# A change to a kernel

A Trainium2 kernel in raw Bass. Each change is traced through the code before it is run; then its result is given, and at the end why.

## The inputs

From the reference program:

~~~python
D_MODEL = 2048
BATCH = 1
SEQ = 256
DEPTH = 2
D_MIX = D_MODEL
ATTN_WIDTH = D_MIX // 2
ATTN_HEAD_DIM = 128
ATTN_HEADS = ATTN_WIDTH // ATTN_HEAD_DIM
ROPE_DIM = ATTN_HEAD_DIM // 4
ROPE_THETA = 500000.0
MOBA_BLOCK = 256
MOBA_TOPK = 3
Q_CHUNK = 16
SSD_WIDTH = D_MIX - ATTN_WIDTH
SSD_HEAD_DIM = 64
SSD_HEADS = SSD_WIDTH // SSD_HEAD_DIM
SSD_GROUPS = 2
SSD_STATE = 128
SSD_CONV = 4
SSD_CHUNK = 128
CONV_DIM = SSD_WIDTH + 2 * SSD_GROUPS * SSD_STATE
IN_DIM = 3 * ATTN_WIDTH + SSD_WIDTH + CONV_DIM + SSD_HEADS
D_FF = 4 * D_MODEL
NORM_EPS = 1e-6
kernel_name = "hymba_moba_ssd_sandwich_trunk"
_drawn_inputs = setup_inputs
def setup_inputs(seed: int = 0) -> dict:
    key = jax.random.key(seed)
    ks = jax.random.split(key, 18)
    f32 = jnp.float32
    def normal(k, shape, scale):
        return jax.random.normal(k, shape, f32) * scale
    def gain(k, shape):
        return 1.0 + 0.05 * jax.random.normal(k, shape, f32)
    x = jax.random.normal(ks[0], (BATCH, SEQ, D_MODEL), f32)
    offset = jax.random.randint(ks[1], (BATCH, 1), 0, 4096, dtype=jnp.int32)
    positions = offset + jnp.arange(SEQ, dtype=jnp.int32)[None, :]
    dt_init = jnp.exp(jax.random.uniform(ks[9], (DEPTH, SSD_HEADS), f32,
                                         math.log(1e-3), math.log(1e-1)))
    dt_bias = dt_init + jnp.log(-jnp.expm1(-dt_init))
    a_log = jnp.log(jax.random.uniform(ks[10], (DEPTH, SSD_HEADS), f32, 1.0, 16.0))
    return {
        "x": x,
        "positions": positions,
        "pre_mix_norm": gain(ks[2], (DEPTH, D_MODEL)),
        "post_mix_norm": gain(ks[3], (DEPTH, D_MODEL)),
        "pre_mlp_norm": gain(ks[4], (DEPTH, D_MODEL)),
        "post_mlp_norm": gain(ks[5], (DEPTH, D_MODEL)),
        "w_in": normal(ks[6], (DEPTH, D_MODEL, IN_DIM), D_MODEL ** -0.5),
        "conv_w": normal(ks[7], (DEPTH, SSD_CONV, CONV_DIM), SSD_CONV ** -0.5),
        "conv_b": normal(ks[8], (DEPTH, CONV_DIM), 0.01),
        "dt_bias": dt_bias,
        "a_log": a_log,
        "d_skip": gain(ks[11], (DEPTH, SSD_HEADS)),
        "attn_out_norm": gain(ks[12], (DEPTH, ATTN_WIDTH)),
        "ssd_out_norm": gain(ks[13], (DEPTH, SSD_WIDTH)),
        "w_out": normal(ks[14], (DEPTH, D_MIX, D_MODEL), D_MIX ** -0.5),
        "w_up": normal(ks[15], (DEPTH, D_MODEL, D_FF), D_MODEL ** -0.5),
        "w_down": normal(ks[16], (DEPTH, D_FF, D_MODEL), D_FF ** -0.5),
    }
def setup_inputs(seed=0):
    import zlib
    import numpy as np
    out = dict(_drawn_inputs(seed))
    spreads = {}
    factors = {'conv_b': 6.096}
    for name, (base, spread) in spreads.items():
        noise = np.random.default_rng([zlib.crc32(name.encode()), seed]).standard_normal(out[name].shape)
        drawn = base * np.exp(spread * noise) if base else spread * noise
        out[name] = __import__('jax').numpy.asarray(drawn.astype(out[name].dtype))
    for name, factor in factors.items():
        out[name] = (out[name] * factor).astype(out[name].dtype)
    return out
~~~

## The kernel

This version passes the check below. Parts that the changes do not touch are left out, as marked.

~~~python
from contextlib import ExitStack
import itertools
import numpy as np
import concourse.bass as bass
from concourse import mybir
ALU = mybir.AluOpType
ACT = mybir.ActivationFunctionType
AX = mybir.AxisListType
F32 = mybir.dt.float32
F32R = mybir.dt.float32r
I32 = mybir.dt.int32
BF16 = mybir.dt.bfloat16
P = 128
DEPTH, D, SEQ, DFF = 2, 2048, 256, 8192
TT = SEQ // P
KT = D // P
# ... lines 17 to 19 left out
SH, SP_, SG, SN, TAPS = 16, 64, 2, 128, 4
# ... lines 21 to 24 left out
RING = 4
CK = 2
CB = 512
NC = KT // CK
W = CK * CB
WARM_UP, WARM_MIX = 5, 9
# ... lines 31 to 37 stand in the diff
NB = B_MLP + QUARTERS * 2 * QB
MIX_SLOTS = B_MLP * NC
COL_Q, COL_K, COL_V, COL_Z, COL_XBC = 0, AW, 2 * AW, 3 * AW, 3 * AW + SW
COL_DT = COL_XBC + CONV
NCT = CONV // P
G_MIX, G_MLP, G_ATTN, G_SSD = 0, KT, 2 * KT, 2 * KT + AW // P
G_TAP = G_SSD + SW // P
G_BIAS = G_TAP + TAPS * NCT
NPRM = G_BIAS + NCT
# ... lines 47 to 50 left out
PE_YOFF = [57, 61]
PE_SCORE = [66 + 6 * p for p in range(4)]
PE_PT = [s + 3 for s in PE_SCORE]
# ... lines 54 to 60 stand in the diff
AD_Y = [53 + 4 * j for j in range(4)]
AD_CONV = {11: (0, 0), 12: (0, 1), 17: (1, 0), 19: (1, 1), 23: (2, 0), 27: (2, 1)}
AD_SILU = [13, 21, 28]
# ... lines 64 to 79 left out
SHIFT, ROOM = 16, 128
# ... lines 81 to 88 left out
def trunk(nc, x, positions, pre_mix_norm, post_mix_norm, pre_mlp_norm, post_mlp_norm, w_in, conv_w,
          conv_b, dt_bias, a_log, d_skip, attn_out_norm, ssd_out_norm, w_out, w_up, w_down, out):
    ctx = ExitStack()
    with ctx:
        def sb(name, shape, dt=F32):
            return ctx.enter_context(nc.sbuf_tensor(name, shape, dt))
        raw = sb("raw", [P, RING, W])
        w_hi = sb("w_hi", [P, RING, W], F32R)
        w_lo_room = sb("w_lo", [P, RING * W + ROOM], F32R)
        x_sb = sb("x_sb", [P, TT, D])
        a_both = sb("a_both", [P, KT, 2, SEQ], F32R)
        u_hi = sb("u_hi", [P, KT, SEQ], F32R)
        u_lo = sb("u_lo", [P, KT, SEQ], F32R)
        ybuf = sb("ybuf", [P, TT * D])
# ... lines 103 to 107 left out
        convr = sb("convr", [P, 2, 2, TAPS - 1 + SEQ])
# ... lines 109 to 111 left out
        ident = sb("ident", [P, P])
# ... lines 113 to 119 left out
        prm = sb("prm", [P, NPRM])
        prm_next = sb("prm_next", [P, DEPTH, NPRM])
# ... lines 122 to 136 left out
        wide = [ctx.enter_context(nc.psum_tensor(f"wide{i}", [P, 4, CB], F32)) for i in range(2)]
        acc = [[wide[0][:, 2 * i + j] for j in range(2)] for i in range(2)]
        M = [wide[1][:, i] for i in range(4)]
        down_acc = [acc[1], [M[2], M[3]]]
        a_hi, a_lo = a_both[:, :, 0], a_both[:, :, 1]
        def ring(room, first):
            return room[:, first:first + RING * W].rearrange("p (c n) -> p c n", c=RING)
        w_lo, w_lo_off = ring(w_lo_room, 0), ring(w_lo_room, SHIFT)
# ... lines 145 to 168 left out
        probs = wk[:, 0:2].rearrange("p a n -> p (a n)")
# ... lines 170 to 173 left out
        per = dict(
            hi_ready=NB * NC,
            split_done=NB * NC,
            mm_done=NB * NC,
            x_ready0=8, x_ready1=10,
            tile_turned=4, tile_hi=4, xT_first=2, xT_mm=16, xT_hi=16, xT_ready=16,
            x_ms=1, x_inv=1,
# ... lines 181 to 187 stand in the diff
            sega_hi=8, sega_ready=8, seg_mm=8, sege_ready=8, segm_ready=8, yd_mm=8, yoff_mm=2,
            y_added=4, yoff_mul=2, yoff_added=2,
            rope_swapped=8, rope_mul=8, rope_cos=8, rope_ready=8,
# ... lines 191 to 203 left out
        sem = {n: ctx.enter_context(nc.semaphore(n)) for n in per}
        raw_landed = [ctx.enter_context(nc.semaphore(f"raw_landed{s}")) for s in range(RING)]
        acc_free = [ctx.enter_context(nc.semaphore(f"acc_free{i}")) for i in range(2)]
# ... lines 207 to 211 left out
        def upto(name, l, n):
            return sem[name], l * per[name] + n
        def chunk(b, c):
# ... lines 215 to 221 stand in the diff
            return (2 if first and c < RING - 1 else 1) if off else 0
        def x_there(l, n, c, t, part=1):
            at = 2 * l + n - 1
            if at < 0:
                return (x_landed[c] if c or part else once["x_first_landed"]), 16
            if t == 0:
# ... lines 228 to 246 stand in the diff
            return sem[f"up_left{j}"], l * per["up_left0"] + 2 * pairs + 2 + n
        def down_left(l, j, pairs, n):
            return sem[f"down_left{j}"], l * per["down_left0"] + 2 * pairs + 2 + n
# ... lines 250 to 257 stand in the diff
            n = SH // SG
            return a[:, g * n:(g + 1) * n].unsqueeze(2).broadcast_to([P, n, SP_])
        def four(a):
# ... lines 261 to 269 left out
        def _(sp):
            def load(b, c, src):
                sp.wait_ge(sem["split_done"], chunk(b, c) + 1)
                sp.dma_start(raw[:, c % RING].rearrange("p (k n) -> p k n", k=CK),
                             src.rearrange("(k p) n -> p k n", p=P)).then_inc(raw_landed[c % RING], 16)
            def load_halves(b, w, l, c0, apart=SEQ):
                for c in range(NC):
                    k, c4 = divmod(c, NC // 2)
                    sp.wait_ge(sem["split_done"], chunk(b, c) + 1)
                    sp.dma_start(raw[:, c % RING].rearrange("p (k n) -> p k n", k=2 * CK),
                                 w[l, c4 * 2 * CK * P:(c4 + 1) * 2 * CK * P, bass.ds(c0 + k * apart, SEQ)]
                                 .rearrange("(k p) n -> p k n", p=P)).then_inc(raw_landed[c % RING], 16)
# ... lines 282 to 284 left out
            def load_v(b, l, i):
                n = v_cols(b)
                for c in range(NC):
                    sp.wait_ge(sem["split_done"], chunk(b, c) + 1)
                    sp.dma_start(in_slot(raw, c, 0, n),
                                 w_in[l, c * CK * P:(c + 1) * CK * P, COL_V + V_ENDS[l][i]:COL_V + V_ENDS[l][i + 1]]
                                 .rearrange("(k p) n -> p k n", p=P)).then_inc(raw_landed[c % RING], 16)
# ... lines 292 to 321 left out
            for t in range(TT):
                for c in range(4):
                    sp.wait_ge(*x_there(DEPTH, 0, c, t))
                    sp.dma_start(out[0, t * P:(t + 1) * P, c * CB:(c + 1) * CB],
                                 x_sb[:, t, c * CB:(c + 1) * CB]).then_inc(once["out_landed"], 16)
            for s in range(RING):
                sp.wait_ge(raw_landed[s], 16 * 2 * DEPTH * NB)
            sp.wait_ge(once["out_landed"], 16 * 4 * TT)
        @block.gpsimd
        def _(pool):
            step, ready = once["const_step"], once["const_ready"]
            pool.memset(ident[:], 0.0).then_inc(step, 1)
            pool.memset(sq[:], 0.0).then_inc(sem["mm_done"], RING)
            pool.memset(ysq[:], 0.0).then_inc(acc_free[0], 2)
            pool.memset(minus_half[:], -0.5).then_inc(acc_free[1], 2)
# ... lines 337 to 349 left out
            pool.memset(convr[:, :, :, 0:TAPS - 1], 0.0).then_inc(ready, 1)
# ... lines 351 to 358 left out
            for i, a in enumerate((dt_bias, a_log, d_skip)):
                pool.dma_start(row_all[:, 0:DEPTH, i], a.partition_broadcast(P)).then_inc(once["row_landed"], 16)
# ... lines 361 to 366 left out
            pool.tensor_scalar(cosT[:], tab_turn, -2.0, 1.0, ALU.mult, ALU.add).then_inc(once["table_ready"], 1)
            pool.memset(row_all[:, DEPTH], 0.0).then_inc(once["row_ready"], 1)
# ... lines 369 to 371 left out
            for l in range(DEPTH):
# ... lines 373 to 379 left out
                pool.wait_ge(sem["mm_done"], RING + chunk(l * NB, 0))
# ... lines 381 to 411 left out
                pool.wait_ge(once["prm_copied"], DEPTH)
# ... lines 413 to 420 left out
        def _(act):
# ... lines 422 to 424 left out
            act.wait_ge(sem["split_done"], RING)
            act.activation(tab_first, mx[0:ROPE, :], ACT.Sin).then_inc(once["table_sin"], 1)
            load_parameters(act, G_MLP, KT, pre_mlp_norm)
            def round_hi(b, c, up=None):
                if up is None:
                    up = b % NB >= B_MLP and (b % NB - B_MLP) % (2 * QB) < QB
                act.wait_ge(raw_landed[c % RING], (b * (NC // RING) + c // RING + 1) * 16)
                act.wait_ge(sem["mm_done"], chunk(b, c) + 1)
                if is_v(b):
                    n = v_cols(b)
                    ins = act.activation(in_slot(w_hi, c, 0, n), in_slot(raw, c, 0, n), ACT.Copy)
                    if b % NB == B_V:
                        act.wait_ge(*upto("wdt_landed", b // NB, 16))
# ... lines 438 to 444 stand in the diff
                        act.activation(w_first[:, c // 2 % 2], raw[:, c % RING, 0:P], ACT.Copy)
                act.activation(w_hi[:, c % RING], raw[:, c % RING], ACT.Copy).then_inc(sem["hi_ready"], 1)
            act.wait_ge(once["prm_first"], 1)
            act.activation(prm[:, 0:KT], M[2][:, 0:KT], ACT.Copy).then_inc(sem["prm_ready"], 1)
            for l in range(DEPTH):
# ... lines 450 to 518 left out
                    x_hi(0, 3, G_MIX)
                    act.activation(tab_last, mx[0:ROPE, :], ACT.Silu)
                for slot in range(AHEAD, MIX_SLOTS + AHEAD):
                    b, c = divmod(slot, NC)
# ... lines 523 to 529 stand in the diff
                    if slot == leaves(0):
                        act.wait_ge(*upto("diag_mm", l, 1))
                        act.activation(inv_row[:], M[0][:, 0:SEQ], ACT.Copy).then_inc(sem["inv_row_ready"], 1)
                    if slot == AD_DT:
# ... lines 534 to 556 left out
                    if slot == AD_STATE:
                        act.wait_ge(*upto("state_mm", l, 1))
                        act.activation(wk[:, 2], M[0][:], ACT.Copy)
                        act.activation(wk[:, 3], M[3][:], ACT.Copy).then_inc(sem["state_ready"], 1)
# ... lines 561 to 566 left out
                    for p in range(4):
# ... lines 568 to 578 left out
                        if slot == AD_PT[p]:
                            act.wait_ge(*upto("pt_mm", l, p + 1))
                            act.activation(probsT[:, 0:3 * P], M[1][:, 0:3 * P], ACT.Copy).then_inc(sem["pt_a"], 1)
                    for i in range(3):
                        if slot == leaves(B_V + i):
                            act.wait_ge(*through(l, B_V + i))
                            for t in range(TT):
                                act.activation(v_tok[:, t, V_ENDS[l][i]:V_ENDS[l][i + 1]],
                                               acc[side(B_V + i)][t][:, 0:v_cols(l * NB + B_V + i)], ACT.Copy,
                                               scale=st[:, X_INV, t:t + 1]).then_inc(acc_free[side(B_V + i)], 1)
                    for g in range(SG):
                        if slot == leaves(B_Z + g):
                            act.wait_ge(*through(l, B_Z + g))
                            for t in range(TT):
                                act.activation(zs[:, t, g * CB:(g + 1) * CB], acc[side(B_Z + g)][t][:], ACT.Silu,
                                               scale=st[:, X_INV, t:t + 1]).then_inc(acc_free[side(B_Z + g)], 1)
# ... lines 595 to 612 left out
                    for i in range(3):
                        if slot == leaves(B_OUT + i):
                            act.wait_ge(*through(l, B_OUT + i))
                            for t in range(TT):
                                square(acc[side(B_OUT + i)][t], ysq[:, t, i:i + 1])
                    if slot == MIX_SLOTS - 1:
                        act.wait_ge(*upto("tile_done", l, 1))
                        square(acc[side(B_MLP - 1)][0], ysq[:, 0, 3:4], D ** -0.5)
                    if slot == MIX_SLOTS - 1 + AHEAD:
                        act.wait_ge(*through(l, B_MLP - 1))
                        square(acc[side(B_MLP - 1)][1], ysq[:, 1, 3:4], D ** -0.5)
                    for i, k in itertools.product(HALVES, range(2)):
                        if slot == half_slot(i, k):
# ... lines 626 to 632 stand in the diff
                        b = l * NB + q * (2 * QB) + i * 2 + (B_MLP + j)
                        first = j == 0 and is_first(q, i)
                        for c in range(AHEAD, NC + AHEAD):
                            split = lambda: round_hi(b + c // NC, c % NC, 2 * i + j + c // NC < QB)
                            if first:
# ... lines 638 to 640 left out
                        if first:
                            assert squares[0] == SQ_X1
                            act.wait_ge(*left(l, B_MLP - 1, 2))
                            load_gain(post_mlp_norm)
                        act.wait_ge(sem["mm_done"], RING + chunk(b + 1, 0))
# ... lines 646 to 656 left out
                def down_pair(q, i):
                    for j in range(2):
# ... lines 659 to 680 left out
                        act.wait_ge(sem["mm_done"], RING + chunk(b + 1, 0))
# ... lines 682 to 693 left out
        def _(pe):
# ... lines 695 to 700 left out
            pe.transpose(M[2][:, 0:KT], probs[0:KT, 0:P], ident[0:KT, 0:KT]).then_inc(once["prm_first"], 1)
            warm(FIRST_WARM[1], M[0])
            def turn_parameters():
                pe.wait_ge(once["mix_landed"], 16)
# ... lines 705 to 711 stand in the diff
            def token_chunk(c, banks, s_hi, s_lo, tiles=range(TT), loaded=False, n=CB, order=range(NC)):
                for kk, t in itertools.product(range(CK), tiles):
                    k = c * CK + kk
                    wh, wl = (w[:, c % RING, kk * CB:kk * CB + n] for w in (w_hi, w_lo))
                    o = banks[t][:, 0:n]
                    sh, sl = (s[:, order[c] * CK + kk, t * P:(t + 1) * P] for s in (s_hi, s_lo))
                    pe.matmul(o, sh, wh, start=(k == 0 and not loaded), stop=False, skip_group_check=loaded)
                    pe.matmul(o, sh, wl, start=False, stop=False, skip_group_check=loaded)
                    ins = pe.matmul(o, sl, wh, start=False, stop=(k == KT - 1), skip_group_check=loaded)
                if TT - 1 in tiles:
# ... lines 722 to 773 stand in the diff
                    for kk in range(2 * CK):
                        kt = c4 * 2 * CK + kk
                        for m in range(2):
                            wh = w(w_hi_off, kk, m)
                            if c % 2 == 0 and (kk, m) == (2 * CK - 1, 1):
# ... lines 779 to 791 stand in the diff
                    pe.wait_ge(sem["hi_ready"], chunk(b, c) + 1)
                    high_weights()
                    take(b, c)
                    ins = low_weights()
                else:
                    take(b, c)
# ... lines 798 to 804 stand in the diff
                    take(b, c)
                    for kk in range(CK):
                        k = c * CK + kk
                        pe.wait_ge(*(hi_ready if kk else first_ready))
                        for m in range(CB // P):
                            pe.matmul(wide[j][:, m, 0:SEQ], w(w_hi_off, kk, m), a_hi[:, k], start=(k == 0), stop=False,
                                      skip_group_check=True)
                            pe.matmul(wide[j][:, m, 0:SEQ], w(w_lo_off, kk, m), a_hi[:, k], start=False, stop=False,
                                      skip_group_check=True)
                    pe.wait_ge(*lo_ready)
# ... lines 815 to 818 left out
                    ins.then_inc(sem["mm_done"], 1)
                    return
                def high_weights():
                    for kk in range(CK):
                        k = c * CK + kk
                        for m in range(CB // P):
                            last = c % 2 == 0 and (kk, m) == (CK - 1, CB // P - 1)
# ... lines 826 to 840 stand in the diff
                    high_weights()
                    take(b, c)
                    ins = low_weights()
                else:
                    take(b, c)
                    low_weights()
                    ins = high_weights()
                ins.then_inc(sem["mm_done"], 1)
            for l in range(DEPTH):
                def x_turn(n, j, tiles=range(TT)):
                    if j % 2 == 0 or tiles != range(TT) or (l, n, j) == (0, 0, 1):
                        for t in tiles:
                            pe.wait_ge(*x_there(l, n, j // 2, t, j if tiles == (1,) or (l, n) == (0, 0) else 1))
                    if j >= 4:
                        pe.wait_ge(*upto("xT_ready", l, 8 * n + j - 3))
                    if tiles == (1,):
                        pe.wait_ge(sem["tile_hi"], 2 * (2 * l + n - 1) + j + 1)
                    for kk in range(2):
                        for t in tiles:
                            k = 2 * j + kk
                            ins = pe.transpose(M[j % 4][:, kk * SEQ + t * P:kk * SEQ + (t + 1) * P],
                                               x_sb[:, t, k * P:(k + 1) * P], ident[:])
                    ins.then_inc(sem["xT_mm" if TT - 1 in tiles else "tile_turned"], 1)
# ... lines 864 to 869 left out
                def first_waits(n):
                    return (upto("xT_first", l, n + 1), upto("xT_hi", l, 8 * n + 1), upto("xT_ready", l, 8 * n + 1))
# ... lines 872 to 936 left out
                def scores(p):
# ... lines 938 to 942 left out
                    for hh in range(2):
                        q, k = qk[:, 4 * p + hh], qk[:, 4 * p + 2 + hh]
                        o = M[0][:, hh * SEQ:(hh + 1) * SEQ]
                        pe.matmul(o, q[:, P:SEQ], k, start=(hh == 0), stop=True,
                                  skip_group_check=True)
                    for hh in range(2):
                        q, k = qk[:, 4 * p + hh], qk[:, 4 * p + 2 + hh]
                        o = M[3][:, hh * P:(hh + 1) * P]
                        ins = pe.matmul(o, q[:, 0:P], k[:, 0:P], start=(hh == 0), stop=True,
                                        skip_group_check=True)
# ... lines 953 to 964 left out
                def values(p):
                    pe.wait_ge(*upto("pt_a", l, p + 1))
                    pe.wait_ge(*upto("pt_v", l, p + 1))
                    pe.wait_ge(*left(l, B_V + (1 if p < 2 else 2), 2))
# ... lines 969 to 988 left out
                def ssd_turn(j):
# ... lines 990 to 994 left out
                    for kk in range(2):
                        for t in range(TT):
                            k = 2 * j + kk
                            ins = pe.transpose(M[SSDT_BANK[j]][:, kk * SEQ + t * P:kk * SEQ + (t + 1) * P],
                                               ys[:, t, k * P:(k + 1) * P], ident[:])
                    ins.then_inc(sem["ssdT_mm"], 1)
                if l:
                    first_turns(0, WARM_MIX, acc[0][0])
                else:
                    x_turn(0, 0)
# ... lines 1005 to 1031 stand in the diff
                        token_chunk(c, acc[side(b)], a_hi, a_lo,
                                    n=CB if b >= B_Z else v_cols(l * NB + b) + (SH if b == B_V else 0))
                    else:
                        last_half = slot >= MIX_SLOTS - NC // 2
                        token_chunk(c, acc[side(b)], u_hi, u_lo, (0,) if last_half else range(TT), order=OUT_ORDER)
# ... lines 1037 to 1043 left out
                    if (l, slot) == (0, NC - 1):
                        pe.wait_ge(once["prm_rest"], 1)
                        pe.wait_ge(once["prm_copied"], DEPTH)
# ... lines 1047 to 1073 left out
                def up_pair(q, i):
                    for j in range(2):
                        first = j == 0 and is_first(q, i)
                        if first:
                            first_turns(1, WARM_UP, M[3])
                            pe.wait_ge(*left(l, B_OUT + 2, 2))
                            pe.wait_ge(*left(l, B_OUT + 3, 2))
                        pe.wait_ge(*up_left(l, j, q * (QB // 2) + i, 0))
                        pe.wait_ge(*down_left(l, j, q * (QB // 2), 0))
                        for c in range(NC):
# ... lines 1084 to 1087 left out
                            wide_chunk(c, j, b, *(first_waits(1) if hi_first else ()))
# ... lines 1089 to 1116 left out
        def _(dve):
            dve.memset(mx[:], 0.0).then_inc(sem["split_done"], RING)
# ... lines 1119 to 1127 left out
                dve.wait_ge(sem["hi_ready"], chunk(b, c) + 1)
# ... lines 1129 to 1138 left out
                    dve.wait_ge(sem["mm_done"], chunk(b, c) + 2)
# ... lines 1140 to 1162 left out
            for l in range(DEPTH):
# ... lines 1164 to 1204 left out
                def update_x(lay, n, c, t):
                    if c == 0:
                        dve.wait_ge(*upto("y_inv", lay, 2 * n + t + 1))
                    dve.wait_ge(*(left(lay, B_OUT + c, t + 1) if not n else upto("y_gained", lay, 2 * c + t + 1) if c < 3
# ... lines 1209 to 1211 left out
                    for i in range(pieces):
                        cols = slice(c * CB + i * n_cols, c * CB + (i + 1) * n_cols)
                        src = wk[:, 1 + t] if n and c == 3 else y[:, t, cols]
                        dve.scalar_tensor_tensor(x_sb[:, t, cols], src, st[:, Y_INV, t:t + 1], x_sb[:, t, cols],
                                                 ALU.mult, ALU.add).then_inc(sem[f"x_ready{t}"], 1)
# ... lines 1217 to 1239 left out
                def dt_inputs():
                    dve.wait_ge(*through(l, B_V))
# ... lines 1242 to 1258 left out
                def dt_ends():
# ... lines 1260 to 1266 left out
                    dve.tensor_copy(adt_hi[:], dts[:, A_DT]).then_inc(sem["adt_hi_ready"], 1)
                    dve.wait_ge(*upto("adt_hi_ready", l, 1))
                    dve.tensor_tensor(adt_lo[:], dts[:, A_DT], adt_hi[:].bitcast(F32), ALU.subtract)\
# ... lines 1270 to 1276 stand in the diff
                            n = n0 + 2 * (TAPS - 1 - tap) + m
                            src = convr[:, k, m, tap:tap + SEQ]
                            wt = prm[:, G_TAP + tap * NCT + ct:G_TAP + tap * NCT + ct + 1]
                            if tap == TAPS - 1:
                                ins = dve.tensor_scalar(xbcT[:, ct], src, wt, prm[:, G_BIAS + ct:G_BIAS + ct + 1],
# ... lines 1282 to 1287 left out
                def two(a):
                    return a.rearrange("p (m s) -> p m s", m=2)
                inv_two = inv_row[:].unsqueeze(1).broadcast_to([P, 2, SEQ])
# ... lines 1291 to 1299 left out
                for slot in range(AHEAD, MIX_SLOTS + AHEAD):
                    b, c = divmod(slot, NC)
                    if slot in AD_ROPE:
                        r = AD_ROPE.index(slot)
                        dve.wait_ge(*upto("half_scaled", l, half(B_QK + r // 2, r % 2)))
                        if r:
                            dve.wait_ge(*upto("rope_ready", l, r))
                    if slot < MIX_SLOTS - 1 + AHEAD:
                        norm_turn(0, slot, G_MIX, lambda: split_lo(l * NB + b, c))
                    if (l, slot) == (0, PRM_SLOT + AHEAD + 1):
# ... lines 1310 to 1316 stand in the diff
                    if slot == AD_DIAG:
                        dve.wait_ge(*upto("x_inv", l, 1))
                        for t in range(TT):
# ... lines 1320 to 1330 stand in the diff
                        dt_inputs()
                    if slot == AD_DT + 1:
                        dt_series()
# ... lines 1334 to 1360 left out
                    for j in range(4):
                        if slot == AD_Y[j]:
# ... lines 1363 to 1366 left out
                            dve.tensor_tensor(ysg, ysg, M[3 * g][:], ALU.add).then_inc(sem["y_added"], 1)
                            if t:
# ... lines 1369 to 1374 left out
                                dve.tensor_tensor(ysg, ysg, wk[:, 2 + g], ALU.add).then_inc(sem["yoff_added"], 1)
                    for r in range(8):
# ... lines 1377 to 1384 left out
                        if slot == AD_ROPE[r] + 1:
# ... lines 1386 to 1388 left out
                            dve.tensor_tensor(rot, rot, rope_t, ALU.add).then_inc(sem["rope_ready"], 1)
                    for p in range(4):
                        if slot == AD_SOFT[p]:
# ... lines 1392 to 1395 left out
                            late, early = two(M[0][:])[:, :, P:SEQ], two(M[3][:, 0:2 * P])
# ... lines 1397 to 1421 left out
                    for g in range(SG):
                        ms, inv = (S0_MS, S0_INV) if g == 0 else (S1_MS, S1_INV)
                        if slot == leaves(B_Z + g):
                            dve.wait_ge(*left(l, B_Z + g, 2))
# ... lines 1426 to 1440 left out
                    def y_gain(i, t):
                        cols = slice(i * CB, (i + 1) * CB)
                        dve.tensor_tensor(y[:, t, cols], acc[side(B_OUT + i)][t][:], zg[:, cols], ALU.mult)\
                            .then_inc(acc_free[side(B_OUT + i)], 1)
# ... lines 1445 to 1460 left out
                    if slot == MIX_SLOTS - 1 + AHEAD:
                        dve.wait_ge(*through(l, B_MLP - 1))
# ... lines 1463 to 1469 left out
                        if slot == AD_ATTNT[j]:
                            to_lo("attnT", j + 1, j, ATTNT_BANK[j], G_ATTN)
                    for i, k in itertools.product(HALVES, range(2)):
# ... lines 1473 to 1479 stand in the diff
                    for j in range(2):
                        b = l * NB + q * (2 * QB) + i * 2 + (B_MLP + j)
                        first = j == 0 and is_first(q, i)
                        for c in range(AHEAD, NC + AHEAD):
                            place = B_MLP + 2 * i + j + c // NC
# ... lines 1485 to 1520 left out
                def down_pair(q, i):
                    for j in range(2):
# ... lines 1523 to 1527 left out
                        def down_add(t):
                            yp = y[:, t, n * CB:(n + 1) * CB]
                            dve.tensor_tensor(yp, yp, down_acc[j][t], ALU.add).then_inc(sem[f"down_left{j}"], 1)
# ... lines 1531 to 1537 left out
                        if not last or n < QB - 1:
# ... lines 1539 to 1542 left out
                            dve.wait_ge(sem["mm_done"], RING + chunk(b + 1, 0))
# ... lines 1544 to 1568 left out
                        dve.wait_ge(sem["mm_done"], RING + chunk(b + 1, 0))
# ... lines 1570 to 1601 left out
~~~

## The check

Each version is built for the chip and then run in the instruction-level simulator with its race detector on. The run must end, and the outputs must be finite and agree with the reference within bounds. A version can fail by a data race, a semaphore race, a deadlock, NaN or inf, wrong values, a read of memory that it has not written, or a refusal by the build. The simulator fills memory that was never written with NaN and refuses most reads of bytes that still belong to an earlier tile.

## Change 1, to the kernel above

~~~diff
--- before.py
+++ after.py
@@ -31,7 +31,7 @@
 FIRST_WARM = (3, 2, 5)
 AHEAD = 3
 B_XBC, B_V, B_QK, B_Z, B_OUT, B_MLP = 0, 3, 6, 10, 12, 16
-HALVES = [1, 2, 6, 7, 8, 9]
+HALVES = [0, 1, 2, 6, 7, 8, 9]
 V_ENDS = [[0, 336, 680, 1024], [0, 336, 680, 1024]]
 QUARTERS = 4
 QB = DFF // QUARTERS // CB
@@ -54,7 +54,7 @@
 PE_PV = [72, 78, 84, 89]
 PE_ATTNT = [93, 94, 95, 96]
 PE_SSDT = [91, 93, 98, 99]
-PRM_SLOT = 2
+PRM_SLOT = 4
 AD_DIAG, AD_DT, AD_DECAY, AD_XDT, AD_CB, AD_STATE = 8, 34, 40, 41, 33, 47
 AD_XTOK = [25, 25, 27, 27]
 AD_SEG = [47 + 2 * i for i in range(8)]
@@ -181,7 +181,7 @@
             diag_ready=1, diag_mm=1, inv_row_ready=1,
             prm_ready=1, wdt_landed=16,
             dt_abs=1, dt_exp=1, row_exp=1, adt_hi_ready=1, adt_ready=1, decay_mm=1, decay_ready=1,
-            right_half=12, half_scaled=12,
+            right_half=14, half_scaled=14,
             conv_step=48, silu_ready=3,
             xtok_mm=4, xtok_ready=4, skip_done=4, xdt_ready=4, xdd_ready=2,
             btok_mm=1, btok_ready=1, cb_mm=1, cbm_ready=1, state_mm=1, state_ready=1,
@@ -215,7 +215,7 @@
             return b * NC + c
         def shifted(place, c):
             if place < B_MLP:
-                off, first = place in HALVES, place in (1, B_QK)
+                off, first = place in HALVES, place in (0, B_QK)
             else:
                 place = (place - B_MLP) % (2 * QB)
                 off, first = place < QB, place == 0
@@ -228,19 +228,19 @@
                 return sem["x_ready0"], 4 * at + c + 1
             return sem["x_ready1"], 5 * at + (c + 2 if c else part + 1)
         def half_through(l, b, k):
-            return sem["mm_done"], RING + chunk(l * NB + b, 0) + NC // 2 * (k + 1)
+            return sem["mm_done"], RING + chunk(l * NB + b, 0) + (NC // 2 * (k + 1) if b else NC)
         def half_left(l, b, k):
-            return acc_free[1 - k], l * PER_ACC + 2 + (2 * b + 2 * k if b < B_V else 8 + 2 * (b - B_QK + 1))
+            return acc_free[1 - k], l * PER_ACC[1 - k] + 2 + 2 * (b + 1 if b < B_V else b - B_QK + 5 - k)
         def half(b, k):
             return 2 * HALVES.index(b) + k + 1
         def half_slot(b, k):
-            return NC * b + NC // 2 * (k + 1) + AHEAD - 1
+            return NC * b + (NC // 2 * (k + 1) if b else NC) + AHEAD - 1
         def through(l, b):
             return sem["mm_done"], RING + chunk(l * NB + b + 1, 0)
-        PER_ACC = 22
+        PER_ACC = [22, 24]
         def left(l, b, n):
-            before = {B_XBC: 0, B_V: 4, B_V + 1: 6, B_V + 2: 6}[b] if b < B_QK else 16 + 2 * ((b - B_Z) // 2)
-            return acc_free[side(b)], l * PER_ACC + before + 2 + n
+            before = {B_V: 6, B_V + 1: 6, B_V + 2: 8}[b] if b < B_QK else 16 + 2 * side(b) + 2 * ((b - B_Z) // 2)
+            return acc_free[side(b)], l * PER_ACC[side(b)] + before + 2 + n
         def side(b):
             return (b + (b >= B_Z)) % 2
         def up_left(l, j, pairs, n):
@@ -250,8 +250,8 @@
         def half_home(b, k):
             r = (b - B_QK) * 2 + k
             return convr[:, k, :, TAPS - 1:] if b < B_V else qk[:, 2 * r:2 * r + 2]
-        def pair(i):
-            return wide[0][:, 2 * i:2 * i + 2]
+        def half_banks(b, k):
+            return wide[1][:, 2:4] if (b, k) == (1, 0) else wide[0][:, 2 - 2 * k:4 - 2 * k]
         def heads8(a, t, g):
             return a[:, t, g * CB:(g + 1) * CB].rearrange("p (h n) -> p h n", h=SH // SG)
         def per_head(a, g):
@@ -438,7 +438,7 @@
                         ins = act.activation(in_slot(w_hi, c, n, SH), wdt[:, c * CK:(c + 1) * CK], ACT.Copy)
                     ins.then_inc(sem["hi_ready"], 1)
                     return
-                if up or type(b) is int and b % NB in HALVES:
+                if up or type(b) is int and b % NB in HALVES and (b % NB, c) != (0, 0):
                     if c % 2 == 0:
                         act.activation(w_last[:, c // 2 % 2], raw[:, c % RING, W - P:W], ACT.Copy)
                     else:
@@ -523,7 +523,7 @@
                     norm_turn(0, slot, G_MIX, lambda: round_hi(l * NB + b, c))
                     if (l, slot) == (0, PRM_SLOT + AHEAD + 1):
                         act.wait_ge(once["prm_mm"], DEPTH)
-                        act.activation(prm[:, KT:NPRM], acc[1][0][:, KT:NPRM], ACT.Copy)\
+                        act.activation(prm[:, KT:NPRM], M[0][:, KT:NPRM], ACT.Copy)\
                             .then_inc(once["prm_rest"], 1)
                     if (l, slot) == (0, AD_DIAG):
                         act.wait_ge(once["prm_rest"], 1)
@@ -626,7 +626,7 @@
                             act.wait_ge(*half_through(l, i, k))
                             if i in (B_XBC + 1, B_XBC + 2):
                                 act.wait_ge(*upto("conv_step", l, 16 * (i - 1) + 8 * (k + 1)))
-                            act.activation(half_home(i, k), pair(1 - k)[:, :, SEQ:2 * SEQ], ACT.Copy)\
+                            act.activation(half_home(i, k), half_banks(i, k)[:, :, SEQ:2 * SEQ], ACT.Copy)\
                                 .then_inc(sem["right_half"], 1)
                 def up_pair(q, i):
                     for j in range(2):
@@ -705,7 +705,7 @@
                 pe.wait_ge(once["prm_landed"], 16 * 3)
                 pe.wait_ge(once["out_norms_landed"], 16 * 2)
                 for l in range(DEPTH):
-                    pe.transpose(acc[1][l][:, 0:NPRM], probs[0:NPRM, l * P:(l + 1) * P], ident[0:NPRM, 0:NPRM])\
+                    pe.transpose(M[0][:, l * P:l * P + NPRM], probs[0:NPRM, l * P:(l + 1) * P], ident[0:NPRM, 0:NPRM])\
                         .then_inc(once["prm_mm"], 1)
             def take(b, c):
                 pe.wait_ge(sem["split_done"], RING + 1 + chunk(b, c))
@@ -722,52 +722,41 @@
                     ins.then_inc(sem["mm_done"], 1)
                 elif c == NC - 1:
                     ins.then_inc(sem["tile_done"], 1)
-            def feature_chunk(c, par, first_ready=None, hi_ready=None, lo_ready=None, late=None):
-                def o(m):
-                    return acc[par][m // 2][:, m % 2 * SEQ:(m % 2 + 1) * SEQ]
+            def first_chunk(first_ready, hi_ready, lo_ready, late=None):
+                def o(m, part):
+                    bank = (m + 2) % 4
+                    return wide[0][:, bank, part * SEQ:(part + 1) * SEQ]
                 def w(a, kk, m):
-                    return a[:, c % RING, kk * CB + m * P:kk * CB + (m + 1) * P]
-                if lo_ready:
-                    def low_weights(kk):
-                        for m in range(CB // P):
-                            ins = pe.matmul(o(m), w(w_lo, kk, m), a_hi[:, c * CK + kk], start=False, stop=False,
-                                            skip_group_check=True)
-                        return ins
-                    if late:
-                        pe.wait_ge(sem["hi_ready"], c + 1)
+                    return a[:, 0, kk * CB + m * P:kk * CB + (m + 1) * P]
+                def low_weights(kk):
+                    for m in range(CB // P):
+                        ins = pe.matmul(o(m, 0), w(w_lo_off, kk, m), a_hi[:, kk], start=False, stop=False,
+                                        skip_group_check=True)
+                    return ins
+                if late:
+                    pe.wait_ge(sem["hi_ready"], 1)
+                for kk in range(CK):
+                    pe.wait_ge(*(hi_ready if kk else first_ready))
+                    for m in range(CB // P):
+                        pe.matmul(o(m, 0), w(w_hi, kk, m), a_hi[:, kk], start=(kk == 0), stop=False,
+                                  skip_group_check=True)
+                    if not late:
+                        low_weights(kk)
+                if late:
+                    late()
+                pe.wait_ge(*lo_ready)
+                for kk in range(CK):
+                    for m in range(CB // P):
+                        ins = pe.matmul(o(m, 1), w(w_hi, kk, m), a_lo[:, kk], start=False, stop=False,
+                                        skip_group_check=True)
+                if late:
+                    take(0, 0)
                     for kk in range(CK):
-                        k = c * CK + kk
-                        pe.wait_ge(*(hi_ready if kk else first_ready))
-                        for m in range(CB // P):
-                            pe.matmul(o(m), w(w_hi, kk, m), a_hi[:, k], start=(k == 0 and m % 2 == 0), stop=False,
-                                      skip_group_check=True)
-                        if not late:
-                            low_weights(kk)
-                    if late:
-                        late()
-                    pe.wait_ge(*lo_ready)
-                    for kk in range(CK):
-                        for m in range(CB // P):
-                            ins = pe.matmul(o(m), w(w_hi, kk, m), a_lo[:, c * CK + kk], start=False, stop=False,
-                                            skip_group_check=True)
-                    if late:
-                        take(0, c)
-                        for kk in range(CK):
-                            ins = low_weights(kk)
-                    ins.then_inc(sem["mm_done"], 1)
-                    return
-                for kk in range(CK):
-                    k = c * CK + kk
-                    for m in range(CB // P):
-                        pe.matmul(o(m), w(w_hi, kk, m), a_hi[:, k], start=(k == 0 and m % 2 == 0), stop=False,
-                                  skip_group_check=True)
-                        pe.matmul(o(m), w(w_hi, kk, m), a_lo[:, k], start=False, stop=False, skip_group_check=True)
-                        ins = pe.matmul(o(m), w(w_lo, kk, m), a_hi[:, k], start=False, stop=(k == KT - 1),
-                                        skip_group_check=True)
+                        ins = low_weights(kk)
                 ins.then_inc(sem["mm_done"], 1)
             def half_chunk(c, b):
                 k, c4 = divmod(c, NC // 2)
-                banks = acc[1 - k]
+                banks = half_banks(b % NB, k)
                 def w(a, kk, m):
                     return a[:, c % RING, kk * SEQ + m * P:kk * SEQ + (m + 1) * P]
                 def high_weights():
@@ -779,13 +768,13 @@
                                 wh = w_last[:, c // 2 % 2]
                             if c % 2 == 1 and (kk, m) == (0, 0):
                                 wh = w_first[:, c // 2 % 2]
-                            ins = pe.matmul(banks[m], wh, a_both[:, kt].rearrange("p a s -> p (a s)"),
+                            ins = pe.matmul(banks[:, m], wh, a_both[:, kt].rearrange("p a s -> p (a s)"),
                                             start=(kt == 0), stop=(kt == KT - 1), skip_group_check=True)
                     return ins
                 def low_weights():
                     for kk in range(2 * CK):
                         for m in range(2):
-                            ins = pe.matmul(banks[m][:, 0:SEQ], w(w_lo_off, kk, m), a_hi[:, c4 * 2 * CK + kk],
+                            ins = pe.matmul(banks[:, m, 0:SEQ], w(w_lo_off, kk, m), a_hi[:, c4 * 2 * CK + kk],
                                             start=False, stop=False, skip_group_check=True)
                     return ins
                 if c % 2 == 0:
@@ -798,7 +787,7 @@
                     low_weights()
                     ins = high_weights()
                 ins.then_inc(sem["mm_done"], 1)
-            def wide_chunk(c, j, b, first_ready=None, hi_ready=None, lo_ready=None):
+            def wide_chunk(c, j, b, first_ready=None, hi_ready=None, lo_ready=None, turned=0):
                 def w(a, kk, m):
                     return a[:, c % RING, kk * CB + m * P:kk * CB + (m + 1) * P]
                 if lo_ready:
@@ -826,15 +815,15 @@
                             first = c % 2 == 1 and (kk, m) == (0, 0)
                             wh = (w_last[:, c // 2 % 2] if last else w_first[:, c // 2 % 2] if first else
                                   w(w_hi_off, kk, m))
-                            ins = pe.matmul(wide[j][:, m], wh, a_both[:, k].rearrange("p a s -> p (a s)"),
+                            ins = pe.matmul(wide[j][:, (m + turned) % 4], wh, a_both[:, k].rearrange("p a s -> p (a s)"),
                                             start=(k == 0), stop=(k == KT - 1), skip_group_check=True)
                     return ins
                 def low_weights():
                     for kk in range(CK):
                         k = c * CK + kk
                         for m in range(CB // P):
-                            ins = pe.matmul(wide[j][:, m, 0:SEQ], w(w_lo_off, kk, m), a_hi[:, k], start=False, stop=False,
-                                            skip_group_check=True)
+                            ins = pe.matmul(wide[j][:, (m + turned) % 4, 0:SEQ], w(w_lo_off, kk, m), a_hi[:, k],
+                                            start=False, stop=False, skip_group_check=True)
                     return ins
                 if c % 2 == 0:
                     pe.wait_ge(sem["hi_ready"], chunk(b, c) + 1)
@@ -1005,27 +994,31 @@
                     warm(FIRST_WARM[2], acc[1][0])
                 for slot in range(MIX_SLOTS):
                     b, c = divmod(slot, NC)
-                    if b in HALVES:
+                    if b == 0:
                         if c == 0:
-                            pe.wait_ge(*((acc_free[1], l * PER_ACC + 2) if b == 1 else left(l, B_V + 2, 2) if b == B_QK
-                                         else half_left(l, b - 1, 0)))
+                            pe.wait_ge(acc_free[0], l * PER_ACC[0] + 2)
+                            pe.wait_ge(acc_free[1], l * PER_ACC[1] + 2)
+                    elif b in HALVES:
+                        if c == 0 and b > 1:
+                            pe.wait_ge(*(left(l, B_V + 2, 2) if b == B_QK else half_left(l, b - 1, 0)))
                         if c == NC // 2:
-                            pe.wait_ge(*(left(l, 0, 2) if b == 1 else left(l, B_V + 1, 2) if b == B_QK
-                                         else half_left(l, b - 1, 1)))
+                            pe.wait_ge(*(left(l, B_V + 1, 2) if b == B_QK else half_left(l, b - 1, 1)))
                     elif c == 0:
                         pe.wait_ge(*left(l, b, 0))
                     if slot == 0:
                         pe.wait_ge(*down_left(l, 0, 0, 0))
                         pe.wait_ge(*down_left(l, 1, 0, 0))
-                    if b not in HALVES and (l or slot):
+                    if b not in HALVES or (slot == 0 and l):
                         take(l * NB + b, c)
                     if b == 0 and c:
                         pe.wait_ge(*upto("xT_ready", l, c + 1))
                     if b == B_OUT:
                         j = OUT_ORDER[c]
                         pe.wait_ge(*(upto("attnT_ready", l, j + 1) if j < 4 else upto("ssdT_ready", l, j - 3)))
-                    if b == 0:
-                        feature_chunk(c, 0, *(() if slot else first_waits(0)), late=(lambda: x_turn(0, 1)) if (l, slot) == (0, 0) else None)
+                    if slot == 0:
+                        first_chunk(*first_waits(0), late=(lambda: x_turn(0, 1)) if l == 0 else None)
+                    elif b == 0:
+                        wide_chunk(c, 0, l * NB, turned=2)
                     elif b in HALVES:
                         half_chunk(c, l * NB + b)
                     elif b < B_OUT:
@@ -1270,7 +1263,7 @@
                         .then_inc(sem["adt_ready"], 1)
                 def conv(b, k):
                     n0 = 16 * b + 8 * k
-                    dve.wait_ge(*(upto("half_scaled", l, half(b, k)) if b else left(l, 0, k + 1)))
+                    dve.wait_ge(*upto("half_scaled", l, half(b, k)))
                     for tap in range(TAPS - 1, -1, -1):
                         for m in range(2):
                             ct = 4 * b + 2 * k + m
@@ -1310,7 +1303,7 @@
                         dve.wait_ge(once["prm_mm"], DEPTH)
                         dve.wait_ge(once["prm_rest"], 1)
                         for i in range(DEPTH):
-                            dve.tensor_copy(prm_next[:, i], acc[1][(i + 1) % DEPTH][:, 0:NPRM])\
+                            dve.tensor_copy(prm_next[:, i], M[0][:, (i + 1) % DEPTH * P:(i + 1) % DEPTH * P + NPRM])\
                                 .then_inc(once["prm_copied"], 1)
                     if slot == AHEAD + 4:
                         x_mean(SQ_X0)
@@ -1320,11 +1313,7 @@
                             ins = dve.tensor_scalar(diag[:, t], ident[:], st[:, X_INV, t:t + 1], None, ALU.mult)
                         ins.then_inc(sem["diag_ready"], 1)
                     if slot == leaves(0):
-                        dve.wait_ge(*through(l, 0))
                         dve.wait_ge(*upto("inv_row_ready", l, 1))
-                        for k in range(2):
-                            dve.tensor_tensor(convr[:, k, :, TAPS - 1:], two(acc[0][k][:]), inv_two, ALU.mult)\
-                                .then_inc(acc_free[0], 1)
                     if slot in AD_CONV:
                         conv(*AD_CONV[slot])
                     if slot == AD_DT:
@@ -1473,7 +1462,7 @@
                         if slot == half_slot(i, k):
                             dst = half_home(i, k)
                             dve.wait_ge(*upto("right_half", l, half(i, k)))
-                            dve.tensor_tensor(dst, pair(1 - k)[:, :, 0:SEQ], dst, ALU.add).then_inc(acc_free[1 - k], 2)
+                            dve.tensor_tensor(dst, half_banks(i, k)[:, :, 0:SEQ], dst, ALU.add).then_inc(acc_free[1 - k], 2)
                             dve.wait_ge(*half_left(l, i, k))
                             dve.tensor_tensor(dst, dst, inv_two, ALU.mult).then_inc(sem["half_scaled"], 1)
                 def up_pair(q, i):
~~~

### Trace

1. The diff, hunk by hunk.
- `HALVES` gains block 0; `PRM_SLOT` goes from 2 to 4.
- `right_half` and `half_scaled` count 14 per layer.
- `shifted`: first-place set becomes `(0, B_QK)`.
- `half_through`, `half_left`, `half_slot`, `PER_ACC = [22, 24]` and `left` recount `mm_done` and `acc_free`.
- `half_banks` replaces `pair`; half (1,0) sits in `wide[1][:, 2:4]`.
- ACT: `w_last`/`w_first` copies for block 0 except chunk 0; `prm` now read from `M[0]`; `half_banks` in the copy.
- PE: parameters turned into `M[0]`; `first_chunk`; `wide_chunk` gains `turned`; new slot waits.
- DVE: `conv` waits on `half_scaled` for every block; `prm_next` from `M[0]`; the block 0 evacuation at `leaves(0)` goes; halves use `half_banks`.

2. Block 0 geometry. `first_chunk` writes feature tile m into bank `(m + 2) % 4` of `wide[0]`, with the hi part in columns 0:256 and the lo part in 256:512. `wide_chunk(..., turned=2)` uses the same bank, so tiles 0,1 are in banks 2,3 and tiles 2,3 in banks 0,1. `half_banks(0, k)` is `wide[0][:, 2 - 2k:4 - 2k]`: k=0 gives banks 2,3 and k=1 gives 0,1. These agree.
Does the lo part's first matmul, with `start=False`, add to stale data? The hi matmul with `start=(kk == 0)` cleared the whole 2 KiB bank's written bits, as the Trainium skill's PSUM page states, so the first lo write overwrites. That closes on `start=(kk == 0)`.

3. Block 0 chunk 0 and the shifted weights. `(b % NB, c) != (0, 0)` skips the edge copy for chunk 0, and `first_chunk` reads full `w_hi` with `w_lo_off`. Chunk 1 uses `w_first`, which the ACT branch fills for odd c. Whether `split_lo` follows the same offset depends on `shifted`, whose result line gives 2 for a first place with c < 3; its consumer is not shown.

4. Parameters. `M[0][:, l * P:l * P + NPRM]` places layer 0 in columns 0:NPRM and layer 1 from 128. `prm` takes `M[0][:, KT:NPRM]`, layer 0. `prm_next[:, i]` takes layer `(i + 1) % 2`. DVE waits `prm_rest`, so its read follows ACT's read. The PE waits on `prm_rest` and `prm_copied` are at slot NC - 1; use of `M[0]` by turns in between rests on lines left out.

5. Count `acc_free` by hand. The pool starts each at 2. Every half adds 2 to `acc_free[1 - k]` through `.then_inc(acc_free[1 - k], 2)`, block 0 now included.
Side 1 in layer 0: halves (0,0), (1,0), (2,0) give 6. V blocks 3 and 5 have side 1, and ACT's copy adds one per t, so 4 more: 10. Halves (6..9,0) add 8: 18. Z block 10 adds 2, OUT 12 and 14 add 4: 24.
Side 0: 6, then V block 4: 8, then four halves: 16, then Z 11, OUT 13 and 15: 22. `PER_ACC = [22, 24]` is right.

6. Check `left`. B_V: 6. B_V+1: 6. B_V+2: 8. Block 10: 16 + 2 = 18. Block 11: 16. Blocks 12, 13, 14, 15: 20, 18, 22, 20. All match step 5.

7. Check `half_left`. For b = 0, 1, 2 it is 2 + 2(b + 1), or 4, 6, 8, which matches the cumulative halves. For b = 6, k = 0 it is 2 + 2 * (6 - 6 + 5 - 0) = 12. Step 5 gives 2 + 10 before this half and 14 after it. For k = 1 it is 2 + 2 * 4 = 10, while the true value after the half is 2 + 8 + 2 = 12.
Can the old formula settle the count? It gave 8 + 2 = 10 net where, before, side 1 had 4 + 4 and side 0 had 2 + 4 + 2, each then 2 more: 10. It was exact. The new layout adds one half to side 1 only, so exact values are 12 and 10 net; the new line gives 10 and 8. Each is one half short.

8. Is the short value already met? `left(0, B_V + 2, 2)` is 8 + 2 + 2 = 12 on `acc_free[1]`, identical to `half_left(0, 6, 0)`. V block 5's evacuation reaches it, and PE waits for exactly that before starting block 6. Likewise `left(0, B_V + 1, 2)` is 10, equal to `half_left(0, 6, 1)`. So the wait orders nothing about half 6 itself. For b = 7, 8, 9 the values 14, 16, 18 on side 1 are reached by the preceding half.

9. First consequence, on DVE at slot `half_slot(6, 0)` = 48 + 4 + 2 = 54. The add writes `dst` in `qk`, then `dve.wait_ge(*half_left(l, i, k))`, already satisfied, then `dve.tensor_tensor(dst, dst, inv_two, ALU.mult)` reads and rewrites it. The add's completion increment is no longer awaited. The Trainium skill's VectorE page says a same-engine read-after-write without a semaphore may read stale data; DRAIN does not make it safe.

10. Second consequence, on PE. At block 7, c = 0, `half_left(l, 6, 0)` passes on V5's count. `half_chunk` for even c waits only `hi_ready` before `high_weights()`, whose `start=(kt == 0)` overwrites `acc[1]`; `take` comes later. Could `hi_ready` for chunk 56 carry DVE's slot-54 read? ACT's `round_hi` waits `raw_landed` and `mm_done` for chunk 52, and the load behind it needs only the split of chunk 52, which precedes the slot-54 add. ACT's own copy of the right half precedes in its queue, but DVE's add waits on that copy and may still be reading. Thus DVE's PSUM read and PE's write of the same banks are also unordered. Halves with k = 1 repeat this on `acc[0]`.

11. Remaining places. `half_through(l, 0, k)` is RING + 8 for both k, and `half_slot(0, k)` is 10, after block 0 ends. `half_left` for b = 0 to 2 closes. `conv(0, k)` at slots 11 and 12 waits on `half_scaled` 1 and 2, which slot 10 produces. Short waits release early, so they cannot block, and each value is reached by one ordered sequence of increments; no hang follows from them.

12. Weighing. The fault in `half_left` for QK blocks is met in layer 0, on every schedule for DVE's add followed by the multiply, since the wait is already satisfied. The PE overwrite of the banks is the same error a few slots later. The race detector should report unordered access before any value comparison, so a data race is the forecast.

Verdict before the run: it fails with a data race (chance of passing: 4 in 100).

### Result

The version failed with a data race.

~~~text
RaceCondition: Single-core race (core 0)
READ(ybuf) without proper synchronization with prior op WRITE(ybuf) which is DVE instruction #214, but this READ is only synchronized with DVE instructions through #207.
Prior Instruction I-13129 : DVE TensorTensor out=[dt.float32@ybuf_set:[[4096, 128], [1, 512]]] in=[dt.float32@wide0_set+1024:[[2048, 128], [512, 2], [1, 256]], dt.float32@ybuf_set:[[4096, 128], [1, 512]]] op=AluOpType.add  update:S[acc_free1]+=2
Current Instruction I-13131 : DVE TensorTensor wait:S[acc_free1]>=12 out=[dt.float32@ybuf_set:[[4096, 128], [1, 512]]] in=[dt.float32@ybuf_set:[[4096, 128], [1, 512]], dt.float32@inv_row_set:[[256, 128], [0, 2], [1, 256]]] op=AluOpType.mult  update:S[half_scaled]++1
~~~

## Trying a fix

Step 7 found this. In the message the multiply I-13131 waits for `acc_free1>=12`, the short `half_left(0, 6, 0)`, while DVE #214, the add I-13129, takes that count from 12 to 14. `B_QK` blocks need 6 in place of 5 in the formula, for both k.

~~~diff
--- before.py
+++ after.py
@@ -231,5 +231,5 @@
             return sem["mm_done"], RING + chunk(l * NB + b, 0) + (NC // 2 * (k + 1) if b else NC)
         def half_left(l, b, k):
-            return acc_free[1 - k], l * PER_ACC[1 - k] + 2 + 2 * (b + 1 if b < B_V else b - B_QK + 5 - k)
+            return acc_free[1 - k], l * PER_ACC[1 - k] + 2 + 2 * (b + 1 if b < B_V else b - B_QK + 6 - k)
         def half(b, k):
             return 2 * HALVES.index(b) + k + 1
~~~

Blocks 6 to 9 now give 14, 16, 18, 20 on `acc_free[1]` and 12, 14, 16, 18 on `acc_free[0]`, each reached exactly by that half's own add. The multiply and the PE's next block both wait for it, and no wait exceeds what is produced. The risk left is a second fault that the first hid: the parameters in `M[0]` beside the turns, or the reuse of `convr` in layer 1, both resting on left-out lines. Chance of passing: 85 in 100.

The patched version passed the check.

The pass bears out the recount of step 7, by which both counts of `half_left` were one half short; the message itself reports only k = 0, and the patch mends both together. The patched version was not run on a chip. It cures the fault: each multiply now waits for its own add. It undoes no part of the change and gives up only the early release of the short wait. The code shows no further place to mend. The pass leaves the forecast's open risks, `M[0]` and `convr`, unreported, but no run tested those hunks alone.

## Why change 1 failed

The rule, which rests on the Trainium skill's VectorE page: queue order alone does not make it safe for a Vector instruction to read what the one before it wrote, and a semaphore wait put between them orders the pair only if it cannot be met before that write completes.

Before the change, the old line asked for 2 + 8 + 2 = 12 against 2 + 4 + 4 = 10 before the add, so it did wait.

A chip could be harmed too: that page reports stale reads measured between consecutive dependent Vector instructions, such as a copy of the tail of a tile just written. That this multiply, which rewrites a whole 512-element tile in place, would be hit as well is inferred.

The trace in hindsight. The forecast was right, by the true cause. Step 7 decided it, with step 8 showing the value already met; step 9 named the pair that the message reports.

Step 10 is false in its conclusion that DVE's read and PE's write of the banks are unordered. Before chunk 56, PE runs chunk 55, an odd chunk, whose `take(b, c)` waits for the split of chunk 55. DVE issues that split at slot 55, behind the slot-54 add in its in-order queue, so the add has read the banks before PE overwrites `acc[1]`, even with the short wait. For k=1, chunk 59 orders the slot-58 add before chunk 60 in the same way. Step 12's sentence on the PE overwrite falls with it. The body of the split is left out, so this rests on its place in the queue and on the count that it raises.

Steps 3 and 4 left the split offsets and the use of `M[0]` open; the patched version keeps both as changed, and its pass settles them for the simulator.

To carry over. When a change adds or moves increments on a shared counting semaphore, recount every wait formula per block and per side, and check that the count cannot reach the threshold without the awaited instruction's own increment, above all for a same-engine in-place read after write. Where it can, look for another wait that orders the pair, as `take(b, c)` of chunk 55 does for the PE here.
